# A change to a kernel

A Trainium2 kernel in Tile for eight cores. Each change is traced through the code before it is run; then its result is given, and at the end why.

## The inputs

From the reference program:

~~~python
D_MODEL = 1024
BATCH = 1
SEQ = 256
DEPTH = 1
HG_HEADS = 4
HG_DK = 128
HG_DV = 128
HG_W = HG_HEADS * HG_DV
HG_CHUNK = 64
HG_F_MIN = 1e-6
DA_HEADS = 4
DA_DQK = 64
DA_DV = 2 * DA_DQK
DA_W = DA_HEADS * DA_DV
DA_QBLOCK = 128
MASK_VALUE = -1e30
RW_HEADS = 8
RW_DH = 64
RW_W = RW_HEADS * RW_DH
RW_LORA_W = 64
RW_LORA_A = 64
RW_LORA_G = 128
RW_IN_SIZES = (RW_W, RW_W, RW_W, RW_LORA_W, RW_LORA_A, RW_LORA_G)
RW_IN_W = 1792
RW_GN_EPS = 64e-5
IN_SIZES = (HG_HEADS * HG_DK, HG_HEADS * HG_DK, HG_W, HG_W,
            DA_HEADS * 2 * DA_DQK, DA_HEADS * 2 * DA_DQK, DA_W, RW_IN_W)
IN_W = 5376
N_BRANCH = 3
MIX_W = HG_W + DA_W + RW_W
N_EXPERTS = 16
N_GROUPS = 4
EXPERTS_PER_GROUP = 4
TOP_K = 2
D_EXPERT = 512
ALPHA = (2.0 * DEPTH) ** 0.25
BETA = (8.0 * DEPTH) ** -0.25
LN_EPS = 1e-5
RMS_EPS = 1e-6
kernel_name = "hybrid_hgrn2_diffattn_rwkv7_groupmoe_deepnorm"
_drawn_inputs = setup_float32
def setup_float32(seed: int = 0) -> dict:
    key = jax.random.key(0)
    ks = iter(jax.random.split(key, 40))
    L, D = DEPTH, D_MODEL
    def nrm(shape, std):
        return std * jax.random.normal(next(ks), shape, jnp.float32)
    return {
        "x": nrm((BATCH, SEQ, D), 1.0),
        "c": nrm((BATCH, D), 1.0),
        "w_ada": nrm((L, D, 6 * D), 0.5 * D ** -0.5),
        "b_ada": nrm((L, 6 * D), 0.02),
        "w_in": nrm((L, D, IN_W), D ** -0.5),
        "hg_lb_logits": nrm((L, HG_HEADS * HG_DK), 1.0),
        "hg_norm_g": 1.0 + nrm((L, HG_DV), 0.02),
        "da_lambda": nrm((L, 4, DA_DQK), 0.1),
        "da_subln_g": 1.0 + nrm((L, DA_DV), 0.02),
        "rw_mu": jax.random.uniform(next(ks), (L, RW_IN_W), jnp.float32),
        "rw_w0": -1.0 + nrm((L, RW_W), 0.5),
        "rw_w_up": nrm((L, RW_LORA_W, RW_W), 0.1),
        "rw_a0": nrm((L, RW_W), 0.1),
        "rw_a_up": nrm((L, RW_LORA_A, RW_W), RW_LORA_A ** -0.5),
        "rw_g_up": nrm((L, RW_LORA_G, RW_W), RW_LORA_G ** -0.5),
        "rw_k_k": 0.85 + nrm((L, RW_W), 0.02),
        "rw_k_a": 1.0 + nrm((L, RW_W), 0.02),
        "rw_r_k": nrm((L, RW_HEADS, RW_DH), 0.1),
        "rw_gn_g": 1.0 + nrm((L, RW_W), 0.02),
        "rw_gn_b": nrm((L, RW_W), 0.02),
        "w_merge": nrm((L, N_BRANCH, D, D), D ** -0.5),
        "b_merge": nrm((L, N_BRANCH, D), 0.02),
        "w_branch": nrm((L, MIX_W, D), BETA * HG_W ** -0.5),
        "w_out": nrm((L, D, D), BETA * D ** -0.5),
        "ln_g": 1.0 + nrm((L, 2, D), 0.02),
        "ln_b": nrm((L, 2, D), 0.02),
        "w_router": nrm((D, N_EXPERTS), D ** -0.5),
        "router_bias": nrm((N_EXPERTS,), 0.01),
        "w_exp_gate": nrm((L, N_EXPERTS, D, D_EXPERT), D ** -0.5),
        "w_exp_up": nrm((L, N_EXPERTS, D, D_EXPERT), D ** -0.5),
        "w_exp_down": nrm((L, N_EXPERTS, D_EXPERT, D), BETA * D_EXPERT ** -0.5),
    }
def setup_float32(seed=0):
    import zlib
    import numpy as np
    out = dict(_drawn_inputs(seed))
    spreads = {}
    factors = {'hg_norm_g': 3.818,
     'da_lambda': 2.688,
     'da_subln_g': 3.991,
     'rw_k_k': 8.0,
     'rw_k_a': 3.735,
     'rw_gn_g': 8.0,
     'rw_gn_b': 8.0,
     'b_merge': 4.056}
    for name, (base, spread) in spreads.items():
        noise = np.random.default_rng([zlib.crc32(name.encode()), seed]).standard_normal(out[name].shape)
        drawn = base * np.exp(spread * noise) if base else spread * noise
        out[name] = __import__('jax').numpy.asarray(drawn.astype(out[name].dtype))
    for name, factor in factors.items():
        out[name] = (out[name] * factor).astype(out[name].dtype)
    return out
def setup_inputs():
    return {k: jnp.asarray(v).astype(jnp.bfloat16) for k, v in setup_float32(0).items()}
~~~

## The kernel

This version passes the check below. Parts that the changes do not touch are left out, as marked.

~~~python
import ml_dtypes
import numpy as np
import concourse.bass as bass
from concourse import mybir
BF = mybir.dt.bfloat16
F32 = mybir.dt.float32
ALU = mybir.AluOpType
ACTF = mybir.ActivationFunctionType
AX = mybir.AxisListType
GROUP = [list(range(8))]
ALPHA = 2.0 ** 0.25
KAPPA = float(np.exp(-0.5))
LEVELS = (64, 32, 16, 8, 4)
LN_EPS, RMS_EPS, GN_EPS, KK_EPS = 1e-5, 1e-6, 64e-5, 1e-12
NLF_MAX = float(-np.log(1e-6))
ECLIP = 1e15
def input_shard_spec():
    a8 = ("core_a", "core_b", "hbm")
    return {
        "w_merge": (None, None, None, a8),
        "b_merge": (None, None, a8),
        "w_branch": (None, None, a8),
# ... lines 23 to 35 left out
    }
def _common_table():
    s = np.arange(128)[:, None]
    t = np.arange(128)[None, :]
    parts = [np.eye(128)]
# ... lines 41 to 50 left out
    return np.concatenate([np.asarray(p, np.float32) for p in parts], axis=1).astype(ml_dtypes.bfloat16)
def _core_table():
    out = np.zeros((8, 128, 528), np.float32)
    i = np.arange(128)[:, None]
# ... lines 55 to 65 left out
def kernel(tc, ins, outs):
    nc = tc.nc
    V, S, G, T, SP = nc.vector, nc.scalar, nc.gpsimd, nc.tensor, nc.sync
    act = S.activation
    common = nc.inline_tensor(_common_table(), name="common_tab")
    percore = nc.inline_tensor(_core_table(), name="core_tab")
    dep = mybir.DependencyInfo(mybir.DependencyClass.Sync, mybir.DependencyReason.DATA)
    def after(i, j):
        tc.add_manual_dep(i.ins, j.ins.name, dep, reason="pace")
    with (
        tc.sbuf_pool(name="sb", bufs=1) as sb,
        tc.tile_pool(name="psum", bufs=8, space=bass.MemoryType.PSUM) as ps,
        nc.allow_low_precision("bf16 activations"),
        nc.allow_non_contiguous_dma("weight slices"),
    ):
        pools = [sb]
        phase1 = tc.sbuf_pool(name="phase1", bufs=1)
        phase2 = tc.sbuf_pool(name="phase2", bufs=1, reuse_waits="tile")
        keep = {}
        def hold(shape, dt, name):
            keep[name] = sb.tile(shape, dt, name=name)
        def st(shape, dt, name, tag=None):
            if name in keep:
                return keep[name]
            return pools[-1].tile(shape, dt, name=name, tag=tag or name)
# ... lines 91 to 93 left out
        for nm in ("pc", "npc", "omp", "mod", "modp"):
# ... lines 95 to 114 left out
        def pt(shape, dt, name):
            return ps.tile(shape, dt, name=name, tag="ps")
        S.add_instruction(mybir.InstLoadActFuncSet(act_func_set_id=6, name=nc.get_next_instruction_name(), engine=S.engine, ins=[], outs=[]))
        s1 = st([56, 128], BF, "s1")
        ctab = st([128, 1536], BF, "ctab")
        xt = st([128, 2, 1024], BF, "xt")
        wada1 = st([128, 8, 256], BF, "wada1")
        wada2 = st([128, 8, 512], BF, "wada2")
        s2 = st([48, 128], BF, "s2")
        G.memset(s2[:], 0.0)
        S.dma_start(out=s1[0:8, :], in_=ins["c"][0].rearrange("(k p) -> k p", p=128))
        S.dma_start(out=s1[8:56, :], in_=ins["b_ada"][0].rearrange("(k p) -> k p", p=128))
        S.dma_start(out=ctab[:, 0:128], in_=common[:, 0:128])
        pid = SP.partition_id()
        off256 = SP.snap(pid * 256)
        off512 = SP.snap(pid * 512)
        off128 = SP.snap((pid // 2) * 128)
        off64 = SP.snap(pid * 64)
        wav = ins["w_ada"][0].rearrange("(k p) c -> p k c", p=128)
        for q in range(2):
            SP.dma_start(out=wada1[:, 4 * q:4 * q + 4, :], in_=wav[:, 4 * q:4 * q + 4, bass.ds(off256, 256)])
        SP.dma_start(out=xt[:], in_=ins["x"][0].rearrange("(a p) d -> p a d", p=128))
        pv = V.partition_id()
        hv = V.snap((pv % 2) * 128)
        win = ins["w_in"]
        def wslice(dst, base, n, off):
            return SP.dma_start(out=dst, in_=win[0, :, bass.ds(off + base, n)].rearrange("(k p) c -> p k c", p=128))
        w_rk = st([128, 8, 128], BF, "w_rk")
        w_v = st([128, 8, 64], BF, "w_v")
        w_lo = st([128, 8, 256], BF, "w_lo")
        w_f = st([128, 8, 128], BF, "w_f")
        w_q = st([128, 8, 128], BF, "w_q")
        w_oiv = st([128, 8, 384], BF, "w_oiv")
        w_dq = st([128, 8, 128], BF, "w_dq")
        w_dk = st([128, 8, 128], BF, "w_dk")
        SP.dma_start(out=w_lo[:], in_=win[0, :, 5120:5376].rearrange("(k p) c -> p k c", p=128))
        wslice(w_rk[:, :, 0:64], 3584, 64, off64)
        wslice(w_rk[:, :, 64:128], 4096, 64, off64)
        wslice(w_v[:], 4608, 64, off64)
        S.dma_start(out=s2[0:16, :], in_=ins["ln_g"][0].rearrange("a (k p) -> (a k) p", p=128))
        S.dma_start(out=s2[16:32, :], in_=ins["ln_b"][0].rearrange("a (k p) -> (a k) p", p=128))
        S.dma_start(out=s2[32:35, :], in_=ins["b_merge"][0])
        S.dma_start(out=s2[35:37, :], in_=ins["rw_mu"][0, 1536:1792].rearrange("(a p) -> a p", p=128))
        for row, nm in ((39, "rw_w0"), (40, "rw_a0"), (41, "rw_k_k"), (42, "rw_k_a")):
            S.dma_start(out=s2[row:row + 1, 0:64], in_=ins[nm][0:1, :])
        S.dma_start(out=s2[43:44, 0:64], in_=ins["rw_r_k"][0, :, :])
        SP.dma_start(out=s2[37:38, 0:64], in_=ins["rw_mu"][0:1, bass.ds(off64, 64)])
        SP.dma_start(out=s2[37:38, 64:128], in_=ins["rw_mu"][0:1, bass.ds(off64 + 512, 64)])
        SP.dma_start(out=s2[38:39, 0:64], in_=ins["rw_mu"][0:1, bass.ds(off64 + 1024, 64)])
        wup = st([128, 2, 64], BF, "wup")
        G.memset(wup[:], 0.0)
        gup = st([128, 64], BF, "gup")
        S.dma_start(out=wup[0:64, 0, :], in_=ins["rw_w_up"][0])
        S.dma_start(out=wup[64:128, 1, :], in_=ins["rw_a_up"][0])
        S.dma_start(out=gup[:], in_=ins["rw_g_up"][0])
        SP.dma_start(out=ctab[:, 128:], in_=common[:, 128:])
        SP.dma_start(out=wada2[:], in_=wav[:, :, bass.ds(off512 + 2048, 512)])
        ktab = st([128, 528], BF, "ktab")
        SP.dma_start(out=ktab[:], in_=percore[bass.ds(pid, 1)].rearrange("o p c -> (o p) c"))
        wslice(w_f[:], 512, 128, off128)
        wslice(w_q[:], 0, 128, off128)
        wslice(w_oiv[:, :, 0:128], 1536, 128, off128)
        wslice(w_oiv[:, :, 128:256], 1024, 128, off128)
        wslice(w_dq[:], 2048, 128, off128)
        wslice(w_dk[:], 2560, 128, off128)
        wslice(w_oiv[:, :, 256:384], 3072, 128, off128)
        gng = st([128, 64], BF, "gng")
        gnb = st([128, 64], BF, "gnb")
        hng = st([128, 128], BF, "hng")
        dsg = st([128, 128], BF, "dsg")
        dlm = st([128, 256], BF, "dlm")
        SP.dma_start(out=gng[:], in_=ins["rw_gn_g"][0:1, :].to_broadcast([128, 64]))
        SP.dma_start(out=gnb[:], in_=ins["rw_gn_b"][0:1, :].to_broadcast([128, 64]))
        SP.dma_start(out=hng[:], in_=ins["hg_norm_g"][0:1, :].to_broadcast([128, 128]))
        SP.dma_start(out=dsg[:], in_=ins["da_subln_g"][0:1, :].to_broadcast([128, 128]))
        SP.dma_start(out=dlm[:], in_=ins["da_lambda"].rearrange("o a d -> o (a d)").to_broadcast([128, 256]))
        ident = ctab[:, 0:128]
        hgmask = ctab[:, 128:896].rearrange("p (l t) -> p l t", l=6)
        m2 = ctab[:, 896:1152].rearrange("p (a t) -> p a t", a=2)
        ml = ctab[:, 1152:1280]
# ... lines 195 to 197 left out
        ones_f = st([128, 128], F32, "ones_f")
# ... lines 199 to 215 left out
        def modulation(w, nj, base, name):
            m_ps = pt([128, nj, 2], F32, name + "_ps")
            for j in range(nj):
                for k in range(8):
                    T.matmul(m_ps[:, j, :], w[:, k, 128 * j:128 * j + 128], csil[:, k, :], start=k == 0, stop=k == 7)
            ml_ = st([128, nj], F32, name + "_l")
            V.tensor_reduce(ml_[:], m_ps[:], AX.X, ALU.add)
            mr_ = st([128, 8, nj], F32, name + "_r")
            with tc.collective(replica_groups=GROUP, shared_outs=[mr_[:]], sems=1) as cc:
                (rv,) = cc.sems
                inc = cc.remote_dma_broadcast_einops(mr_[:], ml_[:], remote_sem=rv, repeat="R p f -> S p R f")
                cc.wait_inc(rv, inc, acquire=[mr_[:]])
            sl = slice(base, base + 8 * nj)
            V.tensor_tensor(mod[:, sl], mr_[:].rearrange("p r j -> p (r j)"), cb[:, 8 + base:8 + base + 8 * nj], ALU.add)
            V.tensor_scalar(modp[:, sl], mod[:, sl], 1.0, None, ALU.add)
        xT = st([128, 8, 256], BF, "xT")
        for kk in range(2):
            xp = pt([128, 4, 256], BF, "xp")
            for b in range(4):
                k = 4 * kk + b
                for a in range(2):
                    T.transpose(xp[:, b, 128 * a:128 * a + 128], xt[:, a, 128 * k:128 * k + 128], ident)
            (V.tensor_copy if kk % 2 else S.copy)(xT[:, 4 * kk:4 * kk + 4, :], xp[:])
        modulation(wada1, 2, 0, "mod1")
        uf = st([128, 8, 256], F32, "uf")
        uh = st([128, 8, 384], BF, "uh")
        ul = st([128, 8, 384], BF, "ul")
        for k in range(8):
            V.tensor_scalar(uf[:, k, :], xT[:, k, :], modp[:, 8 + k:9 + k], mod[:, k:k + 1], ALU.mult, ALU.add)
            S.copy(uh[:, k, 128:384], uf[:, k, :])
            (G if k % 2 else V).tensor_tensor(ul[:, k, 128:384], uf[:, k, :], uh[:, k, 128:384], ALU.subtract)
        V.tensor_copy(uh[:, :, 0:128], uh[:, :, bass.ds(hv + 128, 128)])
        V.tensor_copy(ul[:, :, 0:128], ul[:, :, bass.ds(hv + 128, 128)])
        wm = st([128, 3, 8, 128], BF, "wm", "uf")
        SP.dma_start(out=wm[:], in_=ins["w_merge"][0].rearrange("b (k p) c -> p (b k) c", p=128))
        wb = st([128, 8, 128], BF, "wb")
        wbr = st([128, 8, 128], BF, "wbr")
        SP.dma_start(out=wb[:], in_=ins["w_branch"][0, 0:1024, :].rearrange("(k p) c -> p k c", p=128))
        rwb = ins["w_branch"][0, 1024:1536, :].rearrange("(k p) c -> p k c", p=64)
        SP.dma_start(out=wbr[0:64], in_=rwb)
        SP.dma_start(out=wbr[64:128], in_=rwb)
        wo = st([128, 8, 1024], BF, "wo")
        SP.dma_start(out=wo[:], in_=ins["w_out"][0].rearrange("(k p) c -> p k c", p=128))
        wr = st([128, 8, 16], BF, "wr")
        SP.dma_start(out=wr[:], in_=ins["w_router"].rearrange("(k p) e -> p k e", p=128))
        rbias = st([128, 16], BF, "rbias")
        SP.dma_start(out=rbias[:], in_=ins["router_bias"].rearrange("(o e) -> o e", o=1).to_broadcast([128, 16]))
        wg = [st([128, 8, 512], BF, "wg0"), None]
        wu = [st([128, 8, 512], BF, "wu0"), None]
        def load_gu(e):
            SP.dma_start(out=wg[e][:], in_=ins["w_exp_gate"][0, e].rearrange("(k p) c -> p k c", p=128))
            SP.dma_start(out=wu[e][:], in_=ins["w_exp_up"][0, e].rearrange("(k p) c -> p k c", p=128))
# ... lines 268 to 272 left out
        pc = st([128, 48], F32, "pc")
# ... lines 274 to 276 left out
        omp = st([128, 48], F32, "omp")
        V.tensor_scalar(omp[:], pc[:], -1.0, 1.0, ALU.mult, ALU.add)
        def mm8(o_, ws_, cols):
            for k in range(8):
                T.matmul(o_, ws_[k], uh[:, k, cols], start=k == 0, stop=False)
                T.matmul(o_, ws_[k], ul[:, k, cols], start=False, stop=k == 7)
        def proj(w, m, cols, name, out=None):
            p_ = pt([m, 256], F32, name) if out is None else out
            mm8(p_[:] if out is None else p_, [w[:, k, :] for k in range(8)], cols)
            return p_
        allc = slice(128, 384)
        def shift(p_, m, col, name, dst, parts=None):
            raw = st([m, 257], F32, name + "_raw")
            V.memset(raw[:, 0:1], 0.0)
            S.copy(raw[:, 1:257], p_[:])
            tmp = st([m, 256], F32, name + "_tmp")
            V.tensor_scalar(tmp[:], raw[:, 1:257], omp[0:m, col:col + 1], None, ALU.mult)
            for lo, hi, d in dst:
                V.scalar_tensor_tensor(d, raw[lo:hi, 0:256], pc[lo:hi, col:col + 1], tmp[lo:hi, :], ALU.mult, ALU.add)
        wa_ps = proj(w_lo[:, :, 0:128], 128, allc, "wa_ps")
        waT = st([128, 256], F32, "waT")
        shift(wa_ps, 128, 35, "wa", [(0, 128, waT[:])])
        gd_ps = proj(w_lo[:, :, 128:256], 128, allc, "gd_ps")
        gdT = st([128, 256], F32, "gdT")
        shift(gd_ps, 128, 36, "gd", [(0, 128, gdT[:])])
        rk_ps = proj(w_rk, 128, allc, "rk_ps")
        rT = st([64, 256], F32, "rT")
        kT = st([64, 256], F32, "kT")
        shift(rk_ps, 128, 37, "rk", [(0, 64, rT[:]), (64, 128, kT[:])])
        v_ps = proj(w_v, 64, allc, "v_ps")
        vT = st([64, 256], F32, "vT")
        shift(v_ps, 64, 38, "v", [(0, 64, vT[:])])
        modulation(wada2, 4, 16, "mod2")
        twb = st([128, 256], F32, "twb")
# ... lines 311 to 317 left out
        ya_ps = pt([64, 2, 256], F32, "ya_ps")
        wupf = st([128, 2, 64], F32, "wupf")
        G.tensor_copy(wupf[:], wup[:])
        gupf = st([128, 64], F32, "gupf")
        G.tensor_copy(gupf[:], gup[:])
        T.matmul(ya_ps[:, 0, :], wupf[:, 0, :], twb[:], start=True, stop=True)
        T.matmul(ya_ps[:, 1, :], wupf[:, 1, :], twb[:], start=True, stop=True)
        ya = st([64, 2, 256], F32, "ya")
        act(ya[:, 0, :], ya_ps[:, 0, :], ACTF.Exp, bias=npc[0:64, 39:40], scale=-1.0)
# ... lines 327 to 341 left out
        kkr = st([64, 256], F32, "kkr")
        V.tensor_scalar(kkr[:], kT[:], pc[0:64, 41:42], None, ALU.mult)
        kks = st([64, 256], F32, "kks")
        G.tensor_tensor(kks[:], kkr[:], kkr[:], ALU.mult)
        ss_ps = pt([64, 256], F32, "ss_ps")
        T.matmul(ss_ps[:], ones_f[0:64, 0:64], kks[:], start=True, stop=True)
        rn = st([64, 256], F32, "rn")
        V.tensor_scalar(rn[:], ss_ps[:], KK_EPS, None, ALU.max)
# ... lines 350 to 359 left out
        ar = st([64, 2, 2, 128], F32, "ar")
# ... lines 361 to 364 left out
        V.tensor_tensor(bk[:, 1, :], k2[:], en[:], ALU.mult)
        rkk = st([64, 256], F32, "rkk")
        V.scalar_tensor_tensor(rkk[:], rT[:], pc[0:64, 43:44], k2[:], ALU.mult, ALU.mult)
        gb_ps = pt([128, 2, 2, 128], F32, "gb_ps")
        gk_ps = pt([128, 2, 2, 128], F32, "gk_ps")
        n_ps = pt([128, 2, 128], F32, "n_ps")
        for c in range(2):
            cs = slice(128 * c, 128 * c + 128)
            rhs = ar[:, c].rearrange("p a t -> p (a t)")
            T.matmul(gb_ps[:, c].rearrange("p a t -> p (a t)"), bk[:, 0, cs], rhs, start=True, stop=True)
            T.matmul(n_ps[:, c, :], ar[:, c, 0, :], bk[:, 0, cs], start=True, stop=True)
            T.matmul(gk_ps[:, c].rearrange("p a t -> p (a t)"), bk[:, 1, cs], rhs, start=True, stop=True)
        gbm = st([128, 2, 128], BF, "gbm")
        grb = st([128, 2, 128], F32, "grb")
        gkm = st([128, 2, 2, 128], F32, "gkm")
        nm = st([128, 2, 128], BF, "nm")
# ... lines 381 to 383 left out
        for c in range(2):
            V.tensor_tensor(gkm[:, c], gk_ps[:, c], m2, ALU.mult)
            V.tensor_tensor(grb[:, c], gb_ps[:, c, 1], m2[:, 1], ALU.mult)
        tr_ps = pt([128, 4, 64], F32, "tr_ps")
        for c in range(2):
            T.transpose(tr_ps[:, c, :], vT[:, 128 * c:128 * c + 128], ident_f[0:64, 0:64])
        T.transpose(tr_ps[:, 2, :], bk[:, 0, 0:128], ident_f[0:64, 0:64])
        T.transpose(tr_ps[:, 3, :], bk[:, 1, 0:128], ident_f[0:64, 0:64])
        vtok = st([128, 4, 64], F32, "vtok")
        S.copy(vtok[:], tr_ps[:])
        mt_ps = [pt([128, 128], F32, "mt_ps%d" % c) for c in range(2)]
        mt = None
# ... lines 396 to 401 left out
        for j in range(1, 7):
            for c in range(2):
# ... lines 404 to 406 left out
                sq_ps = pt([128, 2, 128], F32, "sq_ps")
                T.matmul(sq_ps[:, 0, :], pnt[c], pn[c], start=True, stop=True)
                if j < 6:
                    T.matmul(sq_ps[:, 1, :], pn[c], pnt[c], start=True, stop=True)
# ... lines 411 to 416 left out
        for c in range(2):
            m_ = st([128, 128], F32, "mtf%d" % c)
            (V.tensor_copy if c else S.copy)(m_[:], mt_ps[c][:])
            mtf.append(m_)
        x_ps = pt([128, 2, 64], F32, "x_ps")
        w_ps = pt([128, 2, 64], F32, "w_ps")
        xs = st([128, 2, 64], F32, "xs")
        ws = st([128, 2, 64], F32, "ws")
        o_ps = pt([128, 2, 64], F32, "o_ps")
        s_ps = pt([64, 64], F32, "s_ps")
        T.matmul(x_ps[:, 0, :], gkm[:, 0, 0, :], vtok[:, 0, :], start=True, stop=True)
        S.copy(xs[:, 0, :], x_ps[:, 0, :])
        T.matmul(w_ps[:, 0, :], mtf[0][:], xs[:, 0, :], start=True, stop=True)
# ... lines 430 to 445 left out
        T.matmul(o_ps[:, 1, :], ar[:, 1, 1, :], s1s[:], start=False, stop=False)
        T.matmul(o_ps[:, 1, :], grb[:, 1, :], ws[:, 1, :], start=False, stop=True)
        eg = st([128, 256], F32, "eg")
        act(eg[:], gdT[:], ACTF.Exp, scale=-1.0)
        V.tensor_scalar(eg[:], eg[:], ECLIP, 1.0, ALU.min, ALU.add)
        act(eg[:], eg[:], ACTF.Ln)
        sgb = st([128, 256], F32, "sgb")
        act(sgb[:], eg[:], ACTF.Exp, scale=-1.0)
        g_ps = pt([128, 2, 65], F32, "g_ps")
        for c in range(2):
            T.matmul(g_ps[:, c, 0:64], sgb[:, 128 * c:128 * c + 128], gupf[:], start=True, stop=True)
            T.matmul(g_ps[:, c, 64:65], rkk[:, 128 * c:128 * c + 128], ones_f[0:64, 0:1], start=True, stop=True)
        gg = st([128, 2, 65], F32, "gg")
        S.copy(gg[:], g_ps[:])
        bst = st([128, 2, 6], F32, "bst")
        mv = st([128, 2, 2], F32, "mv")
# ... lines 462 to 464 left out
        grs = st([128, 2], F32, "grs")
# ... lines 466 to 468 left out
        on = st([128, 2, 64], F32, "on")
        orw = st([128, 2, 64], F32, "orw")
        for c in range(2):
            V.tensor_scalar(on[:, c, :], o_ps[:, c, :], mv[:, c, 0:1], grs[:, c:c + 1], ALU.subtract, ALU.mult)
        V.tensor_tensor(on[:], on[:], gng[:].unsqueeze(1).to_broadcast([128, 2, 64]), ALU.mult)
        V.tensor_tensor(on[:], on[:], gnb[:].unsqueeze(1).to_broadcast([128, 2, 64]), ALU.add)
        for c in range(2):
            V.scalar_tensor_tensor(on[:, c, :], vtok[:, c, :], gg[:, c, 64:65], on[:, c, :], ALU.mult, ALU.add)
        V.tensor_tensor(orw[:], on[:], gg[:, :, 0:64], ALU.mult)
        ownf = slice(0, 256)
        own = slice(0, 128)
        z_ps = proj(w_f, 128, ownf, "z_ps")
        ze = st([128, 256], F32, "ze")
# ... lines 482 to 508 left out
        iv2_ps = pt([128, 256], F32, "iv2_ps")
        for k in range(8):
            T.matmul(iv2_ps[:], uh[:, k, 128:256], w_oiv[:, k, 128:384], start=k == 0, stop=False)
            T.matmul(iv2_ps[:], ul[:, k, 128:256], w_oiv[:, k, 128:384], start=False, stop=k == 7)
        S.copy(ivb[:, 1, :], iv2_ps[:])
        hd = st([128, 6, 128], F32, "hd", "wada2")
        for l, hs in enumerate(LEVELS):
# ... lines 516 to 535 left out
        at = st([128, 7, 128], F32, "at", "xt")
# ... lines 537 to 572 left out
        dk_ps = proj(w_dk, 128, ownf, "dk_ps")
# ... lines 574 to 583 left out
        pe_ = st([128, 2, 256], F32, "pe_")
        sm = st([128, 2], F32, "sm")
# ... lines 586 to 588 left out
        V.tensor_tensor(sm[:, 1:2], sm[:, 1:2], lam[:], ALU.mult)
        p1 = st([128, 256], F32, "p1")
        G.tensor_scalar(p1[:], pe_[:, 1, :], sm[:, 1:2], None, ALU.mult)
        pb = st([128, 256], F32, "pb")
# ... lines 593 to 608 left out
        oda = st([128, 128], F32, "oda")
        V.scalar_tensor_tensor(oda[:], do_ps[:], dss[:], dsg[:], ALU.mult, ALU.mult)
        gt_ps = []
        gate = st([128, 3, 256], F32, "gate")
# ... lines 613 to 667 left out
        for d in range(8):
            for k in range(8):
                T.matmul(mix[:, d].rearrange("p l j -> p (l j)"), wo[:, k, 128 * d:128 * d + 128], mgR[:, k].rearrange("p l j -> p (l j)"), start=k == 0, stop=k == 7)
        def bc(col):
            return col.unsqueeze(2).to_broadcast([128, 8, 32])
        def norm(r_, name):
            act(r_[:, 1], r_[:, 0], ACTF.Square)
            rs_ = st([128, 2, 32], F32, name + "_rs")
# ... lines 676 to 709 left out
        V.tensor_scalar(x1o[:], x1o[:], ALPHA, None, ALU.mult)
        wrf = st([128, 8, 16], F32, "wrf")
        G.tensor_copy(wrf[:], wr[:])
        lg_ps = pt([32, 16], F32, "lg_ps")
# ... lines 714 to 759 left out
        for e in range(2):
            for m in range(4):
                gp = pt([128, 256], F32, "gp")
                up = pt([128, 256], F32, "up")
# ... lines 764 to 772 left out
        for d in range(8):
            yp = pt([128, 256], F32, "yp")
# ... lines 775 to 807 left out
        SP.dma_start(out=outs[0][0].rearrange("(r j) d -> j r d", j=32), in_=fR[:])
        phase2.__exit__(None, None, None)
~~~

## The check

Each version is built for the chip and then run in the instruction-level simulator with its race detector on. The run must end, and the outputs must be finite and agree with the reference within bounds. A version can fail by a data race, a semaphore race, a deadlock, NaN or inf, wrong values, a read of memory that it has not written, or a refusal by the build. The simulator fills memory that was never written with NaN and refuses most reads of bytes that still belong to an earlier tile. Tile gives a tile its slot at its first write; tiles of one tag take their slots in the order in which the code first writes them, while other ready work may be reordered; a deadlock over slots is found when the kernel is built. The race detector takes semaphore waits and drains, with what follows from them, as order. Queue order serves between TensorE's matmuls and transposes, except in the row-tile case below; on another engine it does not order a compute instruction's write after an earlier compute instruction's read, whatever the distance. It also counts as data races, when nothing orders them, two engines on one PSUM bank and 32-partition quadrant, reads included; two matmuls from different row tiles of one tiling mode into one bank and quadrant; and two Pool instructions in which different Q7 cores both read or both write the same 16 partitions, the cores being counted from each operand's start partition. A wait on an engine's compute instruction covers its earlier compute instructions. Most reads of SBUF or PSUM bytes last written under another tensor's name are refused, padding included.

## Change 1, to the kernel above

~~~diff
--- before.py
+++ after.py
@@ -74,7 +74,7 @@
         tc.add_manual_dep(i.ins, j.ins.name, dep, reason="pace")
     with (
         tc.sbuf_pool(name="sb", bufs=1) as sb,
-        tc.tile_pool(name="psum", bufs=8, space=bass.MemoryType.PSUM) as ps,
+        tc.tile_pool(name="psum", bufs=4, space=bass.MemoryType.PSUM) as ps,
         nc.allow_low_precision("bf16 activations"),
         nc.allow_non_contiguous_dma("weight slices"),
     ):
@@ -114,6 +114,8 @@
         pools.append(phase1.__enter__())
         def pt(shape, dt, name):
             return ps.tile(shape, dt, name=name, tag="ps")
+        def pw(shape, dt, name):
+            return ps.tile(shape, dt, name=name, tag="pw")
         S.add_instruction(mybir.InstLoadActFuncSet(act_func_set_id=6, name=nc.get_next_instruction_name(), engine=S.engine, ins=[], outs=[]))
         s1 = st([56, 128], BF, "s1")
         ctab = st([128, 1536], BF, "ctab")
@@ -121,25 +123,9 @@
         wada1 = st([128, 8, 256], BF, "wada1")
         wada2 = st([128, 8, 512], BF, "wada2")
         s2 = st([48, 128], BF, "s2")
-        G.memset(s2[:], 0.0)
-        S.dma_start(out=s1[0:8, :], in_=ins["c"][0].rearrange("(k p) -> k p", p=128))
-        S.dma_start(out=s1[8:56, :], in_=ins["b_ada"][0].rearrange("(k p) -> k p", p=128))
-        S.dma_start(out=ctab[:, 0:128], in_=common[:, 0:128])
-        pid = SP.partition_id()
-        off256 = SP.snap(pid * 256)
-        off512 = SP.snap(pid * 512)
-        off128 = SP.snap((pid // 2) * 128)
-        off64 = SP.snap(pid * 64)
-        wav = ins["w_ada"][0].rearrange("(k p) c -> p k c", p=128)
-        for q in range(2):
-            SP.dma_start(out=wada1[:, 4 * q:4 * q + 4, :], in_=wav[:, 4 * q:4 * q + 4, bass.ds(off256, 256)])
-        SP.dma_start(out=xt[:], in_=ins["x"][0].rearrange("(a p) d -> p a d", p=128))
-        pv = V.partition_id()
-        hv = V.snap((pv % 2) * 128)
-        win = ins["w_in"]
-        def wslice(dst, base, n, off):
-            return SP.dma_start(out=dst, in_=win[0, :, bass.ds(off + base, n)].rearrange("(k p) c -> p k c", p=128))
-        w_rk = st([128, 8, 128], BF, "w_rk")
+        wup = st([128, 2, 64], BF, "wup")
+        gup = st([128, 64], BF, "gup")
+        w_rk = st([128, 8, 2, 64], BF, "w_rk")
         w_v = st([128, 8, 64], BF, "w_v")
         w_lo = st([128, 8, 256], BF, "w_lo")
         w_f = st([128, 8, 128], BF, "w_f")
@@ -147,47 +133,41 @@
         w_oiv = st([128, 8, 384], BF, "w_oiv")
         w_dq = st([128, 8, 128], BF, "w_dq")
         w_dk = st([128, 8, 128], BF, "w_dk")
+        ktab = st([128, 528], BF, "ktab")
+        V.memset(s2[:], 0.0)
+        V.memset(wup[:], 0.0)
+        S.dma_start(out=s1[0:8, :], in_=ins["c"][0].rearrange("(k p) -> k p", p=128))
+        S.dma_start(out=ctab[:, 0:128], in_=common[:, 0:128])
+        S.dma_start(out=s1[8:56, :], in_=ins["b_ada"][0].rearrange("(k p) -> k p", p=128))
+        pid = SP.partition_id()
+        off256 = SP.snap(pid * 256)
+        off512 = SP.snap(pid * 512)
+        off128 = SP.snap((pid // 2) * 128)
+        off64 = SP.snap(pid * 64)
+        wav = ins["w_ada"][0].rearrange("(k p) c -> p k c", p=128)
+        SP.dma_start(out=wada1[:], in_=wav[:, :, bass.ds(off256, 256)])
+        SP.dma_start(out=xt[:], in_=ins["x"][0].rearrange("(a p) d -> p a d", p=128))
+        pv = V.partition_id()
+        hv = V.snap((pv % 2) * 128)
+        win = ins["w_in"]
+        def wslice(dst, base, n, off):
+            return SP.dma_start(out=dst, in_=win[0, :, bass.ds(off + base, n)].rearrange("(k p) c -> p k c", p=128))
         SP.dma_start(out=w_lo[:], in_=win[0, :, 5120:5376].rearrange("(k p) c -> p k c", p=128))
-        wslice(w_rk[:, :, 0:64], 3584, 64, off64)
-        wslice(w_rk[:, :, 64:128], 4096, 64, off64)
+        for j in range(2):
+            SP.dma_start(out=w_rk[:, :, j, :], in_=win[0, :, bass.ds(off64 + 3584 + 512 * j, 64)].rearrange("(k p) c -> p k c", p=128))
         wslice(w_v[:], 4608, 64, off64)
-        S.dma_start(out=s2[0:16, :], in_=ins["ln_g"][0].rearrange("a (k p) -> (a k) p", p=128))
-        S.dma_start(out=s2[16:32, :], in_=ins["ln_b"][0].rearrange("a (k p) -> (a k) p", p=128))
-        S.dma_start(out=s2[32:35, :], in_=ins["b_merge"][0])
-        S.dma_start(out=s2[35:37, :], in_=ins["rw_mu"][0, 1536:1792].rearrange("(a p) -> a p", p=128))
+        SP.dma_start(out=s2[35:37, :], in_=ins["rw_mu"][0, 1536:1792].rearrange("(a p) -> a p", p=128))
+        SP.dma_start(out=s2[37:38, :].rearrange("o (a q) -> o a q", a=2), in_=ins["rw_mu"][0:1, 0:1024].rearrange("o (a q) -> o a q", a=2)[:, :, bass.ds(off64, 64)])
+        SP.dma_start(out=s2[38:39, 0:64], in_=ins["rw_mu"][0:1, bass.ds(off64 + 1024, 64)])
         for row, nm in ((39, "rw_w0"), (40, "rw_a0"), (41, "rw_k_k"), (42, "rw_k_a")):
-            S.dma_start(out=s2[row:row + 1, 0:64], in_=ins[nm][0:1, :])
-        S.dma_start(out=s2[43:44, 0:64], in_=ins["rw_r_k"][0, :, :])
-        SP.dma_start(out=s2[37:38, 0:64], in_=ins["rw_mu"][0:1, bass.ds(off64, 64)])
-        SP.dma_start(out=s2[37:38, 64:128], in_=ins["rw_mu"][0:1, bass.ds(off64 + 512, 64)])
-        SP.dma_start(out=s2[38:39, 0:64], in_=ins["rw_mu"][0:1, bass.ds(off64 + 1024, 64)])
-        wup = st([128, 2, 64], BF, "wup")
-        G.memset(wup[:], 0.0)
-        gup = st([128, 64], BF, "gup")
-        S.dma_start(out=wup[0:64, 0, :], in_=ins["rw_w_up"][0])
-        S.dma_start(out=wup[64:128, 1, :], in_=ins["rw_a_up"][0])
-        S.dma_start(out=gup[:], in_=ins["rw_g_up"][0])
-        SP.dma_start(out=ctab[:, 128:], in_=common[:, 128:])
-        SP.dma_start(out=wada2[:], in_=wav[:, :, bass.ds(off512 + 2048, 512)])
-        ktab = st([128, 528], BF, "ktab")
-        SP.dma_start(out=ktab[:], in_=percore[bass.ds(pid, 1)].rearrange("o p c -> (o p) c"))
-        wslice(w_f[:], 512, 128, off128)
-        wslice(w_q[:], 0, 128, off128)
-        wslice(w_oiv[:, :, 0:128], 1536, 128, off128)
-        wslice(w_oiv[:, :, 128:256], 1024, 128, off128)
-        wslice(w_dq[:], 2048, 128, off128)
-        wslice(w_dk[:], 2560, 128, off128)
-        wslice(w_oiv[:, :, 256:384], 3072, 128, off128)
-        gng = st([128, 64], BF, "gng")
-        gnb = st([128, 64], BF, "gnb")
-        hng = st([128, 128], BF, "hng")
-        dsg = st([128, 128], BF, "dsg")
-        dlm = st([128, 256], BF, "dlm")
-        SP.dma_start(out=gng[:], in_=ins["rw_gn_g"][0:1, :].to_broadcast([128, 64]))
-        SP.dma_start(out=gnb[:], in_=ins["rw_gn_b"][0:1, :].to_broadcast([128, 64]))
-        SP.dma_start(out=hng[:], in_=ins["hg_norm_g"][0:1, :].to_broadcast([128, 128]))
-        SP.dma_start(out=dsg[:], in_=ins["da_subln_g"][0:1, :].to_broadcast([128, 128]))
-        SP.dma_start(out=dlm[:], in_=ins["da_lambda"].rearrange("o a d -> o (a d)").to_broadcast([128, 256]))
+            SP.dma_start(out=s2[row:row + 1, 0:64], in_=ins[nm][0:1, :])
+        SP.dma_start(out=s2[43:44, 0:64], in_=ins["rw_r_k"][0, :, :])
+        SP.dma_start(out=wup[0:64, 0, :], in_=ins["rw_w_up"][0])
+        SP.dma_start(out=wup[64:128, 1, :], in_=ins["rw_a_up"][0])
+        SP.dma_start(out=s2[32:35, :], in_=ins["b_merge"][0])
+        SP.dma_start(out=s2[0:16, :], in_=ins["ln_g"][0].rearrange("a (k p) -> (a k) p", p=128))
+        SP.dma_start(out=s2[16:32, :], in_=ins["ln_b"][0].rearrange("a (k p) -> (a k) p", p=128))
+        SP.dma_start(out=gup[:], in_=ins["rw_g_up"][0])
         ident = ctab[:, 0:128]
         hgmask = ctab[:, 128:896].rearrange("p (l t) -> p l t", l=6)
         m2 = ctab[:, 896:1152].rearrange("p (a t) -> p a t", a=2)
@@ -213,13 +193,14 @@
         V.tensor_tensor(csil[:, :, 1], ce[:], csil[:, :, 0], ALU.subtract)
         mod = st([128, 48], F32, "mod")
         modp = st([128, 48], F32, "modp")
+        modl_inst = []
         def modulation(w, nj, base, name):
             m_ps = pt([128, nj, 2], F32, name + "_ps")
             for j in range(nj):
                 for k in range(8):
                     T.matmul(m_ps[:, j, :], w[:, k, 128 * j:128 * j + 128], csil[:, k, :], start=k == 0, stop=k == 7)
             ml_ = st([128, nj], F32, name + "_l")
-            V.tensor_reduce(ml_[:], m_ps[:], AX.X, ALU.add)
+            modl_inst.append(V.tensor_reduce(ml_[:], m_ps[:], AX.X, ALU.add))
             mr_ = st([128, 8, nj], F32, name + "_r")
             with tc.collective(replica_groups=GROUP, shared_outs=[mr_[:]], sems=1) as cc:
                 (rv,) = cc.sems
@@ -237,15 +218,41 @@
                     T.transpose(xp[:, b, 128 * a:128 * a + 128], xt[:, a, 128 * k:128 * k + 128], ident)
             (V.tensor_copy if kk % 2 else S.copy)(xT[:, 4 * kk:4 * kk + 4, :], xp[:])
         modulation(wada1, 2, 0, "mod1")
+        gated = [
+            SP.dma_start(out=ctab[:, 128:], in_=common[:, 128:]),
+            wslice(w_f[:], 512, 128, off128),
+            wslice(w_q[:], 0, 128, off128),
+            wslice(w_oiv[:, :, 0:128], 1536, 128, off128),
+            wslice(w_oiv[:, :, 128:256], 1024, 128, off128),
+            SP.dma_start(out=ktab[:], in_=percore[bass.ds(pid, 1)].rearrange("o p c -> (o p) c")),
+            wslice(w_dq[:], 2048, 128, off128),
+            wslice(w_dk[:], 2560, 128, off128),
+            wslice(w_oiv[:, :, 256:384], 3072, 128, off128),
+        ]
+        gng = st([128, 64], BF, "gng")
+        gnb = st([128, 64], BF, "gnb")
+        hng = st([128, 128], BF, "hng")
+        dsg = st([128, 128], BF, "dsg")
+        dlm = st([128, 256], BF, "dlm")
+        SP.dma_start(out=gng[:], in_=ins["rw_gn_g"][0:1, :].to_broadcast([128, 64]))
+        SP.dma_start(out=gnb[:], in_=ins["rw_gn_b"][0:1, :].to_broadcast([128, 64]))
+        SP.dma_start(out=hng[:], in_=ins["hg_norm_g"][0:1, :].to_broadcast([128, 128]))
+        SP.dma_start(out=dsg[:], in_=ins["da_subln_g"][0:1, :].to_broadcast([128, 128]))
+        SP.dma_start(out=dlm[:], in_=ins["da_lambda"].rearrange("o a d -> o (a d)").to_broadcast([128, 256]))
+        SP.dma_start(out=wada2[:], in_=wav[:, :, bass.ds(off512 + 2048, 512)])
+        for g_ in gated:
+            after(g_, modl_inst[0])
         uf = st([128, 8, 256], F32, "uf")
-        uh = st([128, 8, 384], BF, "uh")
-        ul = st([128, 8, 384], BF, "ul")
+        uh = st([128, 8, 386], BF, "uh")
+        ul = st([128, 8, 386], BF, "ul")
+        G.memset(uh[:, :, 128:130], 0.0)
+        G.memset(ul[:, :, 128:130], 0.0)
         for k in range(8):
             V.tensor_scalar(uf[:, k, :], xT[:, k, :], modp[:, 8 + k:9 + k], mod[:, k:k + 1], ALU.mult, ALU.add)
-            S.copy(uh[:, k, 128:384], uf[:, k, :])
-            (G if k % 2 else V).tensor_tensor(ul[:, k, 128:384], uf[:, k, :], uh[:, k, 128:384], ALU.subtract)
-        V.tensor_copy(uh[:, :, 0:128], uh[:, :, bass.ds(hv + 128, 128)])
-        V.tensor_copy(ul[:, :, 0:128], ul[:, :, bass.ds(hv + 128, 128)])
+            S.copy(uh[:, k, 130:386], uf[:, k, :])
+            (G if k in (1, 4, 6) else V).tensor_tensor(ul[:, k, 130:386], uf[:, k, :], uh[:, k, 130:386], ALU.subtract)
+        V.tensor_copy(uh[:, :, 0:128], uh[:, :, bass.ds(hv + 130, 128)])
+        V.tensor_copy(ul[:, :, 0:128], ul[:, :, bass.ds(hv + 130, 128)])
         wm = st([128, 3, 8, 128], BF, "wm", "uf")
         SP.dma_start(out=wm[:], in_=ins["w_merge"][0].rearrange("b (k p) c -> p (b k) c", p=128))
         wb = st([128, 8, 128], BF, "wb")
@@ -280,33 +287,33 @@
             for k in range(8):
                 T.matmul(o_, ws_[k], uh[:, k, cols], start=k == 0, stop=False)
                 T.matmul(o_, ws_[k], ul[:, k, cols], start=False, stop=k == 7)
+        def proj2(o_, w):
+            for cols, half_ in ((slice(0, 128), 0), (slice(130, 258), 1)):
+                mm8(o_[:, 128 * half_:128 * half_ + 128], [w[:, k, :] for k in range(8)], cols)
         def proj(w, m, cols, name, out=None):
-            p_ = pt([m, 256], F32, name) if out is None else out
+            p_ = pw([m, 257], F32, name) if out is None else out
             mm8(p_[:] if out is None else p_, [w[:, k, :] for k in range(8)], cols)
             return p_
-        allc = slice(128, 384)
-        def shift(p_, m, col, name, dst, parts=None):
-            raw = st([m, 257], F32, name + "_raw")
-            V.memset(raw[:, 0:1], 0.0)
-            S.copy(raw[:, 1:257], p_[:])
+        allc = slice(130, 386)
+        shc = slice(129, 386)
+        def shift(p_, m, col, name, dst):
             tmp = st([m, 256], F32, name + "_tmp")
-            V.tensor_scalar(tmp[:], raw[:, 1:257], omp[0:m, col:col + 1], None, ALU.mult)
+            act(tmp[:], p_[:, 1:257], ACTF.Copy, scale=omp[0:m, col:col + 1])
             for lo, hi, d in dst:
-                V.scalar_tensor_tensor(d, raw[lo:hi, 0:256], pc[lo:hi, col:col + 1], tmp[lo:hi, :], ALU.mult, ALU.add)
-        wa_ps = proj(w_lo[:, :, 0:128], 128, allc, "wa_ps")
+                V.scalar_tensor_tensor(d, p_[lo:hi, 0:256], pc[lo:hi, col:col + 1], tmp[lo:hi, :], ALU.mult, ALU.add)
+        wa_ps = proj(w_lo[:, :, 0:128], 128, shc, "wa_ps")
         waT = st([128, 256], F32, "waT")
         shift(wa_ps, 128, 35, "wa", [(0, 128, waT[:])])
-        gd_ps = proj(w_lo[:, :, 128:256], 128, allc, "gd_ps")
+        gd_ps = proj(w_lo[:, :, 128:256], 128, shc, "gd_ps")
         gdT = st([128, 256], F32, "gdT")
         shift(gd_ps, 128, 36, "gd", [(0, 128, gdT[:])])
-        rk_ps = proj(w_rk, 128, allc, "rk_ps")
+        rk_ps = proj(w_rk[:].rearrange("p k a q -> p k (a q)"), 128, shc, "rk_ps")
         rT = st([64, 256], F32, "rT")
         kT = st([64, 256], F32, "kT")
         shift(rk_ps, 128, 37, "rk", [(0, 64, rT[:]), (64, 128, kT[:])])
-        v_ps = proj(w_v, 64, allc, "v_ps")
+        v_ps = proj(w_v, 64, shc, "v_ps")
         vT = st([64, 256], F32, "vT")
         shift(v_ps, 64, 38, "v", [(0, 64, vT[:])])
-        modulation(wada2, 4, 16, "mod2")
         twb = st([128, 256], F32, "twb")
         ew = st([64, 256], F32, "ew")
         act(ew[:], waT[0:64, :], ACTF.Exp, scale=-2.0)
@@ -315,11 +322,11 @@
         act(ew[:], ew[:], ACTF.Exp, scale=-1.0)
         V.tensor_scalar(twb[0:64, :], ew[:], 2.0, -1.0, ALU.mult, ALU.add)
         V.tensor_copy(twb[64:128, :], waT[64:128, :])
-        ya_ps = pt([64, 2, 256], F32, "ya_ps")
+        ya_ps = pw([64, 2, 256], F32, "ya_ps")
         wupf = st([128, 2, 64], F32, "wupf")
-        G.tensor_copy(wupf[:], wup[:])
+        V.tensor_copy(wupf[:], wup[:])
         gupf = st([128, 64], F32, "gupf")
-        G.tensor_copy(gupf[:], gup[:])
+        V.tensor_copy(gupf[:], gup[:])
         T.matmul(ya_ps[:, 0, :], wupf[:, 0, :], twb[:], start=True, stop=True)
         T.matmul(ya_ps[:, 1, :], wupf[:, 1, :], twb[:], start=True, stop=True)
         ya = st([64, 2, 256], F32, "ya")
@@ -342,8 +349,8 @@
         kkr = st([64, 256], F32, "kkr")
         V.tensor_scalar(kkr[:], kT[:], pc[0:64, 41:42], None, ALU.mult)
         kks = st([64, 256], F32, "kks")
-        G.tensor_tensor(kks[:], kkr[:], kkr[:], ALU.mult)
-        ss_ps = pt([64, 256], F32, "ss_ps")
+        act(kks[:], kkr[:], ACTF.Square)
+        ss_ps = pw([64, 256], F32, "ss_ps")
         T.matmul(ss_ps[:], ones_f[0:64, 0:64], kks[:], start=True, stop=True)
         rn = st([64, 256], F32, "rn")
         V.tensor_scalar(rn[:], ss_ps[:], KK_EPS, None, ALU.max)
@@ -365,14 +372,17 @@
         V.tensor_tensor(bk[:, 1, :], k2[:], en[:], ALU.mult)
         rkk = st([64, 256], F32, "rkk")
         V.scalar_tensor_tensor(rkk[:], rT[:], pc[0:64, 43:44], k2[:], ALU.mult, ALU.mult)
-        gb_ps = pt([128, 2, 2, 128], F32, "gb_ps")
-        gk_ps = pt([128, 2, 2, 128], F32, "gk_ps")
-        n_ps = pt([128, 2, 128], F32, "n_ps")
+        gb_ps = pw([128, 2, 2, 128], F32, "gb_ps")
+        gk_ps = pw([128, 2, 2, 128], F32, "gk_ps")
+        n_ps = pw([128, 2, 128], F32, "n_ps")
         for c in range(2):
             cs = slice(128 * c, 128 * c + 128)
             rhs = ar[:, c].rearrange("p a t -> p (a t)")
             T.matmul(gb_ps[:, c].rearrange("p a t -> p (a t)"), bk[:, 0, cs], rhs, start=True, stop=True)
             T.matmul(n_ps[:, c, :], ar[:, c, 0, :], bk[:, 0, cs], start=True, stop=True)
+        for c in range(2):
+            cs = slice(128 * c, 128 * c + 128)
+            rhs = ar[:, c].rearrange("p a t -> p (a t)")
             T.matmul(gk_ps[:, c].rearrange("p a t -> p (a t)"), bk[:, 1, cs], rhs, start=True, stop=True)
         gbm = st([128, 2, 128], BF, "gbm")
         grb = st([128, 2, 128], F32, "grb")
@@ -384,14 +394,32 @@
         for c in range(2):
             V.tensor_tensor(gkm[:, c], gk_ps[:, c], m2, ALU.mult)
             V.tensor_tensor(grb[:, c], gb_ps[:, c, 1], m2[:, 1], ALU.mult)
-        tr_ps = pt([128, 4, 64], F32, "tr_ps")
+        tr_ps = pw([128, 4, 64], F32, "tr_ps")
         for c in range(2):
             T.transpose(tr_ps[:, c, :], vT[:, 128 * c:128 * c + 128], ident_f[0:64, 0:64])
         T.transpose(tr_ps[:, 2, :], bk[:, 0, 0:128], ident_f[0:64, 0:64])
         T.transpose(tr_ps[:, 3, :], bk[:, 1, 0:128], ident_f[0:64, 0:64])
         vtok = st([128, 4, 64], F32, "vtok")
         S.copy(vtok[:], tr_ps[:])
-        mt_ps = [pt([128, 128], F32, "mt_ps%d" % c) for c in range(2)]
+        eg = st([128, 256], F32, "eg")
+        act(eg[:], gdT[:], ACTF.Exp, scale=-1.0)
+        V.tensor_scalar(eg[:], eg[:], ECLIP, 1.0, ALU.min, ALU.add)
+        act(eg[:], eg[:], ACTF.Ln)
+        sgb = st([128, 256], F32, "sgb")
+        act(sgb[:], eg[:], ACTF.Exp, scale=-1.0)
+        g_ps = pw([128, 2, 65], F32, "g_ps")
+        for c in range(2):
+            T.matmul(g_ps[:, c, 0:64], sgb[:, 128 * c:128 * c + 128], gupf[:], start=True, stop=True)
+            T.matmul(g_ps[:, c, 64:65], rkk[:, 128 * c:128 * c + 128], ones_f[0:64, 0:1], start=True, stop=True)
+        gg = st([128, 2, 65], F32, "gg")
+        S.copy(gg[:], g_ps[:])
+        gsc = st([128, 2, 64], F32, "gsc")
+        gof = st([128, 2, 64], F32, "gof")
+        V.tensor_tensor(gsc[:], gg[:, :, 0:64], gng[:].unsqueeze(1).to_broadcast([128, 2, 64]), ALU.mult)
+        for c in range(2):
+            V.scalar_tensor_tensor(gof[:, c, :], vtok[:, c, :], gg[:, c, 64:65], gnb[:], ALU.mult, ALU.add)
+        V.tensor_tensor(gof[:], gof[:], gg[:, :, 0:64], ALU.mult)
+        mt_ps = [pw([128, 128], F32, "mt_ps%d" % c) for c in range(2)]
         mt = None
         pn = [nm[:, c, :] for c in range(2)]
         pnt = [gbm[:, c, :] for c in range(2)]
@@ -404,7 +432,7 @@
                 m_ = st([128, 128], BF, "mts%d_%d" % (c, j), "mts%d_%d" % (c, j % 2))
                 (V.tensor_copy if c else S.copy)(m_[:], mt_ps[c][:])
                 mts[c] = m_
-                sq_ps = pt([128, 2, 128], F32, "sq_ps")
+                sq_ps = pw([128, 2, 128], F32, "sq_ps")
                 T.matmul(sq_ps[:, 0, :], pnt[c], pn[c], start=True, stop=True)
                 if j < 6:
                     T.matmul(sq_ps[:, 1, :], pn[c], pnt[c], start=True, stop=True)
@@ -418,12 +446,12 @@
             m_ = st([128, 128], F32, "mtf%d" % c)
             (V.tensor_copy if c else S.copy)(m_[:], mt_ps[c][:])
             mtf.append(m_)
-        x_ps = pt([128, 2, 64], F32, "x_ps")
-        w_ps = pt([128, 2, 64], F32, "w_ps")
+        x_ps = pw([128, 2, 64], F32, "x_ps")
+        w_ps = pw([128, 2, 64], F32, "w_ps")
         xs = st([128, 2, 64], F32, "xs")
         ws = st([128, 2, 64], F32, "ws")
-        o_ps = pt([128, 2, 64], F32, "o_ps")
-        s_ps = pt([64, 64], F32, "s_ps")
+        o_ps = pw([128, 2, 64], F32, "o_ps")
+        s_ps = pw([64, 64], F32, "s_ps")
         T.matmul(x_ps[:, 0, :], gkm[:, 0, 0, :], vtok[:, 0, :], start=True, stop=True)
         S.copy(xs[:, 0, :], x_ps[:, 0, :])
         T.matmul(w_ps[:, 0, :], mtf[0][:], xs[:, 0, :], start=True, stop=True)
@@ -445,18 +473,6 @@
         T.matmul(o_ps[:, 1, :], gkm[:, 1, 1, :], vtok[:, 1, :], start=True, stop=False)
         T.matmul(o_ps[:, 1, :], ar[:, 1, 1, :], s1s[:], start=False, stop=False)
         T.matmul(o_ps[:, 1, :], grb[:, 1, :], ws[:, 1, :], start=False, stop=True)
-        eg = st([128, 256], F32, "eg")
-        act(eg[:], gdT[:], ACTF.Exp, scale=-1.0)
-        V.tensor_scalar(eg[:], eg[:], ECLIP, 1.0, ALU.min, ALU.add)
-        act(eg[:], eg[:], ACTF.Ln)
-        sgb = st([128, 256], F32, "sgb")
-        act(sgb[:], eg[:], ACTF.Exp, scale=-1.0)
-        g_ps = pt([128, 2, 65], F32, "g_ps")
-        for c in range(2):
-            T.matmul(g_ps[:, c, 0:64], sgb[:, 128 * c:128 * c + 128], gupf[:], start=True, stop=True)
-            T.matmul(g_ps[:, c, 64:65], rkk[:, 128 * c:128 * c + 128], ones_f[0:64, 0:1], start=True, stop=True)
-        gg = st([128, 2, 65], F32, "gg")
-        S.copy(gg[:], g_ps[:])
         bst = st([128, 2, 6], F32, "bst")
         mv = st([128, 2, 2], F32, "mv")
         for c in range(2):
@@ -469,15 +485,13 @@
         on = st([128, 2, 64], F32, "on")
         orw = st([128, 2, 64], F32, "orw")
         for c in range(2):
-            V.tensor_scalar(on[:, c, :], o_ps[:, c, :], mv[:, c, 0:1], grs[:, c:c + 1], ALU.subtract, ALU.mult)
-        V.tensor_tensor(on[:], on[:], gng[:].unsqueeze(1).to_broadcast([128, 2, 64]), ALU.mult)
-        V.tensor_tensor(on[:], on[:], gnb[:].unsqueeze(1).to_broadcast([128, 2, 64]), ALU.add)
-        for c in range(2):
-            V.scalar_tensor_tensor(on[:, c, :], vtok[:, c, :], gg[:, c, 64:65], on[:, c, :], ALU.mult, ALU.add)
-        V.tensor_tensor(orw[:], on[:], gg[:, :, 0:64], ALU.mult)
+            V.scalar_tensor_tensor(on[:, c, :], o_ps[:, c, :], mv[:, c, 0:1], gsc[:, c, :], ALU.subtract, ALU.mult)
+        for c in range(2):
+            V.scalar_tensor_tensor(orw[:, c, :], on[:, c, :], grs[:, c:c + 1], gof[:, c, :], ALU.mult, ALU.add)
         ownf = slice(0, 256)
         own = slice(0, 128)
-        z_ps = proj(w_f, 128, ownf, "z_ps")
+        z_ps = pt([128, 256], F32, "z_ps")
+        proj2(z_ps, w_f)
         ze = st([128, 256], F32, "ze")
         act(ze[:], z_ps[:], ACTF.Exp, scale=-1.0)
         V.tensor_scalar(ze[:], ze[:], ECLIP, 1.0, ALU.min, ALU.add)
@@ -508,8 +522,8 @@
         V.tensor_tensor(ogs[:], ogs[:], hng[:], ALU.mult)
         iv2_ps = pt([128, 256], F32, "iv2_ps")
         for k in range(8):
-            T.matmul(iv2_ps[:], uh[:, k, 128:256], w_oiv[:, k, 128:384], start=k == 0, stop=False)
-            T.matmul(iv2_ps[:], ul[:, k, 128:256], w_oiv[:, k, 128:384], start=False, stop=k == 7)
+            T.matmul(iv2_ps[:], uh[:, k, 130:258], w_oiv[:, k, 128:384], start=k == 0, stop=False)
+            T.matmul(iv2_ps[:], ul[:, k, 130:258], w_oiv[:, k, 128:384], start=False, stop=k == 7)
         S.copy(ivb[:, 1, :], iv2_ps[:])
         hd = st([128, 6, 128], F32, "hd", "wada2")
         for l, hs in enumerate(LEVELS):
@@ -570,7 +584,8 @@
         G.memset(dqb[:], 0.0)
         S.copy(dqb[0:64, 0, :], dq_ps[0:64, :])
         V.tensor_copy(dqb[64:128, 1, :], dq_ps[64:128, :])
-        dk_ps = proj(w_dk, 128, ownf, "dk_ps")
+        dk_ps = pt([128, 256], F32, "dk_ps")
+        proj2(dk_ps, w_dk)
         dkb = st([128, 256], F32, "dkb")
         S.copy(dkb[:], dk_ps[:])
         sc_ps = pt([128, 2, 256], F32, "sc_ps")
@@ -588,7 +603,7 @@
         V.reciprocal(sm[:], sm[:])
         V.tensor_tensor(sm[:, 1:2], sm[:, 1:2], lam[:], ALU.mult)
         p1 = st([128, 256], F32, "p1")
-        G.tensor_scalar(p1[:], pe_[:, 1, :], sm[:, 1:2], None, ALU.mult)
+        act(p1[:], pe_[:, 1, :], ACTF.Copy, scale=sm[:, 1:2])
         pb = st([128, 256], F32, "pb")
         V.scalar_tensor_tensor(pb[:], pe_[:, 0, :], sm[:, 0:1], p1[:], ALU.mult, ALU.subtract)
         pT_ps = pt([128, 2, 128], F32, "pT_ps")
@@ -608,6 +623,7 @@
         V.tensor_scalar(dss[:], dss[:], 1.0 - (0.8 - 0.6), None, ALU.mult)
         oda = st([128, 128], F32, "oda")
         V.scalar_tensor_tensor(oda[:], do_ps[:], dss[:], dsg[:], ALU.mult, ALU.mult)
+        modulation(wada2, 4, 16, "mod2")
         gt_ps = []
         gate = st([128, 3, 256], F32, "gate")
         for b in range(3):
@@ -709,7 +725,7 @@
             cc.wait_inc(rv, inc, acquire=[uR[:]])
         V.tensor_scalar(x1o[:], x1o[:], ALPHA, None, ALU.mult)
         wrf = st([128, 8, 16], F32, "wrf")
-        G.tensor_copy(wrf[:], wr[:])
+        V.tensor_copy(wrf[:], wr[:])
         lg_ps = pt([32, 16], F32, "lg_ps")
         for k in range(8):
             T.matmul(lg_ps[:], u2f[:, k, :], wrf[:, k, :], start=k == 0, stop=k == 7)
@@ -760,7 +776,7 @@
         for e in range(2):
             for m in range(4):
                 gp = pt([128, 256], F32, "gp")
-                up = pt([128, 256], F32, "up")
+                up = pw([128, 256], F32, "up")
                 for k in range(8):
                     T.matmul(gp[:], wg[e][:, k, 128 * m:128 * m + 128], uR[:, :, k, :], start=k == 0, stop=k == 7)
                 for k in range(8):
@@ -771,7 +787,7 @@
                 G.tensor_tensor(hT[:, e, m, :], sg[:], cbr[:, e, :], ALU.mult)
         ys = st([128, 8, 8, 32], BF, "ys")
         for d in range(8):
-            yp = pt([128, 256], F32, "yp")
+            yp = (pw if d % 2 else pt)([128, 256], F32, "yp")
             for e in range(2):
                 for m in range(4):
                     T.matmul(yp[:], wd[:, e, m, 128 * d:128 * d + 128], hT[:, e, m, :], start=e == 0 and m == 0, stop=e == 1 and m == 3)
~~~

### Trace

1. The diff, hunk by hunk.
- The PSUM pool goes from `bufs=8` to `bufs=4`; new `pw` allocates under tag "pw", and `pt` keeps tag "ps".
- Prologue: `wup`, `gup`, `ktab` are declared earlier; `w_rk` becomes `[128, 8, 2, 64]`; memsets move from G to V; small loads move from the Activation queue to SP; one DMA fills row 37 of `s2`.
- `modulation` records its `tensor_reduce` in `modl_inst`.
- Nine loads (`gated`), five broadcasts and the load of `wada2` move after mod1; the nine get `after(g_, modl_inst[0])`.
- `uh`, `ul` grow to 386 columns with zeros at 128:130; data starts at 130.
- `proj2` is new; `proj` allocates `pw([m, 257])`; `shift` reads PSUM directly.
- `modulation(wada2, 4, 16, "mod2")` leaves its place after `shift(v_ps...)`.
- Many RWKV tiles go to `pw`; the `gk_ps` matmuls get their own loop; `kks`, `wupf`, `gupf` change engine.
- The `eg`/`g_ps`/`gg` block moves before `mt_ps`; `gsc`, `gof` replace part of the norm tail.
- `z_ps` and `dk_ps` become `pt` plus `proj2`; the `iv2_ps` slices shift by 2; `p1` moves to ScalarE.
- `modulation(wada2...)` is reinserted after `oda`; `wrf` moves to V; `up` and odd `yp` use `pw`.

2. PSUM capacity. Every PSUM tile printed fits one 2 KiB bank: `ya_ps` and `gb_ps` are 512 fp32, and `proj` is 257 fp32 = 1028 bytes. Two tags of 4 slots take 8 banks, which is what the Trainium skill's PSUM page gives. Capacity is met.

3. Do the "pw" slots suffice in the RWKV part? `gb_ps`, `gk_ps`, `n_ps`, `tr_ps` take four. `g_ps` then takes a slot that one of them has freed; the printed reader of `gb_ps`, `grb[:, c]`, for one, is before it in the code. `mt_ps` 0 and 1 stay live through the loop, leaving two slots for `sq_ps`: j=1, c=0 and c=1 take them; j=2 reuses them after their copies; j=6 likewise. Then `x_ps`, `w_ps`, `o_ps`, `s_ps` need four, and `mt_ps` are read by the `mtf` copies before those. No shortage is visible here; the copies of `sq_ps` are partly left out.

4. Are the new columns of `uh` written before they are read? `shc = slice(129, 386)` reads column 129, written by `G.memset(uh[:, :, 128:130], 0.0)`, and 130:386, written by `S.copy(uh[:, k, 130:386], ...)`. `ul` has the same two column ranges, written by `G.memset` and by the `tensor_tensor` subtracts. The dynamic read `hv + 130` with hv = 128 ends at 386, inside the tile. Output column 0 is thus zero and column 1+t is token t, so `p_[:, 0:256]` is the shifted sequence and `p_[:, 1:257]` the plain one. That equals the old `raw`.

5. Is `shift` legal? The `scalar_tensor_tensor` has one PSUM tensor input (`p_`) and one SBUF tensor input (`tmp`), within the one-PSUM-input rule of the Trainium skill's PSUM page. Activation and Vector both read one bank; Tile serializes that pair.

6. Are the halves in `proj2` safe in one bank? The group for `o_[:, 0:128]` ends with k == 7 before the second group's start flag clears bits. Only bits are cleared and group one is complete, so the values hold. The source columns 0:128 and 130:258 skip the zero pair, which is right.

7. Row 37 of `s2`: the source view is `[1, 2, 64]` at stride 512, offset off64, and the destination `[1, 2, 64]`. The two parts are mu at off64 and off64 + 512, as before. The `w_rk` halves likewise use bases 3584 and 4096.

8. Can the gates close a cycle? `after` makes the SP load follow `modl_inst[0]`, whose inputs are `wada1` (issued earlier on SP) and `csil`. Identity columns `ctab[:, 0:128]` come over the Activation queue. The lines between the views of `ctab` and `csil` are partly left out; whether one reads `ctab[:, 128:]`, now loaded later, cannot be settled from the text and is not counted.

9. Is the regrouped norm equal? Before: ((o − m)·rs·gng + gnb + v·s)·g. Now `on` = (o − m)·g·gng and `orw` = `on`·rs + (v·s + gnb)·g. The terms agree. `gng` and `gnb` are loaded before this point in the code.

10. What does the move of mod2 do to `wada2`? Its slot is shared: `wada2 = st([128, 8, 512], BF, "wada2")` has tag "wada2", and `hd = st([128, 6, 128], F32, "hd", "wada2")` has the same tag in a `bufs=1` pool. One slot serves both. The order of first writes is the `wada2` DMA, then `hd` in the LEVELS section. The slot can pass to `hd` only after the last reader of `wada2`. That reader is `T.matmul(m_ps[:, j, :], w[:, k, 128 * j:128 * j + 128], ...)` inside `modulation(wada2, 4, 16, "mod2")`. Before the change that call stood after `shift(v_ps...)`, well ahead of `hd`. Now it follows `oda`, long after `hd`.

11. Could the scheduler save this by running the mod2 matmuls early? Their operands, `wada2` and `csil`, are ready. Their output is `m_ps = pt([128, nj, 2], ...)` under tag "ps". Tiles of one tag are first written in code order, so `mod2_ps` follows every "ps" tile named before it, among them `iv2_ps`, the PSUM tiles of the HGRN section, `dk_ps`, `sc_ps`, `pT_ps`, `do_ps`. The HGRN section turns `hd` into `at` and its output through matmuls, and a matmul can write only PSUM; the unchanged allocator in that region is `pt`. Those lines are partly left out, but `hd` holds per-level operands whose products must reach PSUM before the branch finishes.

12. Following the chain by hand: first write of `hd` waits for the release of `wada2`; that waits for 4 × 8 = 32 mod2 matmuls (j 0..3, k 0..7); the first of them needs its "ps" slot after the HGRN tiles; those tiles are written by matmuls that consume `hd`. The cycle closes. With 4 slots, a "ps" tile stuck unwritten blocks every later one, independent of engine speed. Of the other tag reuses, `at` on "xt" is harmless because the `xt` transposes are still earlier in the code, and `wm` on "uf" still follows the readers of `uf`.

13. Remaining places. `act(p1[:], ..., ACTF.Copy, scale=sm[:, 1:2])` uses a `[128, 1]` scale, which ScalarE takes. `up` and `gp` alternate over separate tags without conflict. `wrf` on V reads SBUF only. `kks` by Square has the same value as before.

14. Weighing. The arithmetic, padding, PSUM capacity and operand checks close. The one fault is the single "wada2" slot, demanded by `hd` while `wada2` still has readers placed after it and tied behind "ps" order. It does not depend on timing and would be met when the kernel is built, ahead of any numeric comparison. The forecast is a slot deadlock.

Verdict before the run: it deadlocks (chance of passing: 4 in 100).

### Result

The version deadlocked.

~~~text
concourse.bass_interp.DeadlockException: Deadlock detected!
Tile hd_749 (needed by I-750, InstTensorTensor from kernel.py::532) is waiting for a slot of tag 'wada2' of pool 'phase1' (bufs=1); all of that tag's slots are held by wada2_133.
If the tiles on a line above must be live at the same time, raise bufs= for their tag or give some of them another tag.
Core 0, ins I-756, InstActivation from kernel.py::535 deadlocked waiting for instruction I-753, InstTensorTensor from kernel.py::532 to complete in instruction I-756
Core 0, ins I-756, InstActivation from kernel.py::535 deadlocked waiting for instruction I-750, InstTensorTensor from kernel.py::532 to complete in instruction I-756
Core 0, ins I-758, InstActivation from kernel.py::537 deadlocked waiting for instruction I-753, InstTensorTensor from kernel.py::532 to complete in instruction I-758
Core 0, ins I-758, InstActivation from kernel.py::537 deadlocked waiting for instruction I-750, InstTensorTensor from kernel.py::532 to complete in instruction I-758
Core 0, ins I-758, InstActivation from kernel.py::537 de
~~~

## Trying a fix

Steps 10 to 12 found it: hd_749, needed by I-750 at line 532, waits for the one "wada2" slot, held by wada2_133 until the moved mod2 matmuls. The repair must separate the two lifetimes; a tag of its own for `hd` keeps mod2 late.

~~~diff
--- before.py
+++ after.py
@@ -526,5 +526,5 @@
             T.matmul(iv2_ps[:], ul[:, k, 130:258], w_oiv[:, k, 128:384], start=False, stop=k == 7)
         S.copy(ivb[:, 1, :], iv2_ps[:])
-        hd = st([128, 6, 128], F32, "hd", "wada2")
+        hd = st([128, 6, 128], F32, "hd")
         for l, hs in enumerate(LEVELS):
             nb = 64 // hs
~~~

With its own tag `hd` no longer waits for mod2, so the HGRN tiles and then `mod2_ps` can follow. The tag adds 3072 bytes per partition. The change removed four `raw` tiles of 1028 bytes and added 1088 bytes for `gsc`, `gof` and padding, so space stays about level. A left-out tile on "wada2" or a left-out early reader of `ctab[:, 128:]` could still fail, yet passing looks more likely. Chance of passing: 74 in 100.

The patched version passed the check.

The pass bears out the shared slot as the fault and shows that the space sufficed; the patched version was not run on a chip. The patch cures the fault and keeps mod2 late. It gives up the reuse of the bytes of `wada2` by `hd`, 3072 bytes per partition. The forecast's doubts about left-out users of "wada2" and early readers of `ctab[:, 128:]` were guesses, and neither stopped this check.

## Why change 1 failed

The rule that decides comes from the code and is borne out by the message: in this `bufs=1` pool one tag has one slot, which passes on only after the last access, read or write, to its holder, here the last mod2 matmul. Before the change the mod2 call stood right after `shift(v_ps, ...)`, ahead of `hd`, so the shared tag was safe. The link back through "ps" stays likely, since it rests on left-out lines and the message does not print it.

On a chip. The build stops while the instructions are being ordered, so no program exists and nothing reaches a chip.

The trace in hindsight. The forecast was right. Step 10 decided it, by pairing the tag of `hd` with the new place of the mod2 call; steps 11 and 12 supplied the way the circle closes. The recounts hold: nine gated loads, 32 mod2 matmuls, and a dynamic read ending at 130 + 128 + 128 = 386.

Steps 11 and 12 rested partly on left-out lines, the HGRN matmuls that consume `hd`; the message shows Activations waiting on `InstTensorTensor` instructions of that section but not those matmuls. Step 3 left the `sq_ps` copies open and step 8 left open an early reader of `ctab[:, 128:]`. The patched version keeps both places unchanged, so its pass settles both for this check.

To carry over. When a change moves the last reader of a tile later, look for another tile that borrows its `bufs=1` tag, and check whether that reader waits, through its operands or through the slot of its own output, for work that needs the borrower.
